# A change to a kernel

A Trainium2 kernel in raw Bass. Each change is traced through the code before it is run; then its result is given, and at the end why.

## The inputs

From the reference program:

~~~python
D_MODEL = 1024
BATCH = 1
SEQ = 512
DEPTH = 2
CHUNK = 64
Q_BLOCK = 128
EPS = 1e-6
NEG_INF = -1e30
MLA_HEADS = 8
QK_NOPE = 64
QK_ROPE = 32
V_HEAD = 64
Q_LORA = 256
KV_LORA = 128
ROPE_THETA = 10000.0
MLA_WIDTH = MLA_HEADS * V_HEAD
POOL_WINDOWS = (2, 4, 8, 16)
POOL_GROUPS = 4
POOL_GROUP_DIM = 64
POOL_WIDTH = POOL_GROUPS * POOL_GROUP_DIM
POOL_MAX_WIN = 16
SGU_BLOCK = 128
SGU_GROUPS = 4
SGU_GROUP_DIM = 64
SGU_WIDTH = SGU_GROUPS * SGU_GROUP_DIM
CONV_K = 3
CONV_WIDTH = 256
N_BRANCH = 4
D_FF = ((8 * D_MODEL + 3 * 256 - 1) // (3 * 256)) * 256
IN_SIZES = (Q_LORA, KV_LORA, QK_ROPE, POOL_WIDTH, SGU_WIDTH, SGU_WIDTH,
            CONV_WIDTH, CONV_WIDTH, CONV_WIDTH, N_BRANCH * D_MODEL)
IN_WIDTH = sum(IN_SIZES)
N_A = DEPTH // 2
N_B = DEPTH - N_A
LEFT_CHUNKS = 8
BAND = (LEFT_CHUNKS + 1) * CHUNK
PAD = LEFT_CHUNKS * CHUNK
D_RNN = D_MODEL
LRU_BLOCKS = 8
LRU_BW = D_RNN // LRU_BLOCKS
CONV_W = 4
LRU_C = 8.0
N_HEADS = 16
HEAD_DIM = D_MODEL // N_HEADS
def setup_inputs(seed=0):
    out = dict(first_inputs(seed))
    for name, value in second_inputs(seed + 1).items():
        if name != "x":
            out[name + "_2"] = value
    return out
def setup_inputs(seed=0):
    import zlib
    import numpy as np
    out = dict(_drawn_inputs(seed))
    spreads = {}
    factors = {'g_cq': 6.738,
     'g_ckv': 4.102,
     'a_norm_2': 4.298,
     'a_conv_b_2': 3.94,
     'a_b_gate_2': 8.0,
     'kv_norm_2': 8.0,
     'k_norm_2': 8.0,
     'b_norm_2': 8.0,
     'b_q_norm_2': 8.0,
     'b_rel_bias_2': 8.0}
    for name, (base, spread) in spreads.items():
        noise = np.random.default_rng([zlib.crc32(name.encode()), seed]).standard_normal(out[name].shape)
        drawn = base * np.exp(spread * noise) if base else spread * noise
        out[name] = __import__('jax').numpy.asarray(drawn.astype(out[name].dtype))
    for name, factor in factors.items():
        out[name] = (out[name] * factor).astype(out[name].dtype)
    return out
~~~

## The kernel

This version passes the check below. Parts that the changes do not touch are left out, as marked.

~~~python
import concourse.bass as bass
from concourse import mybir
from contextlib import ExitStack
F32 = mybir.dt.float32
F32R = mybir.dt.float32r
ALU = mybir.AluOpType
ACT = mybir.ActivationFunctionType
AX = mybir.AxisListType
P = 128
S = 512
D = 1024
DT = D // P
# ... lines 13 to 18 left out
UNIT = 8 * P
WSLOTS = 4
# ... lines 21 to 33 left out
QUARTERS = 4
U_AIN, U_AGATE, U_AOUT = 16, 2, DT
U_MLP = QUARTERS * 2 * DT
# ... lines 37 to 44 left out
_names += [("a_norm", 8), ("a_conv", 32), ("a_conv_b", 8), ("a_bg", 16), ("a_lam", 8), ("kv_norm", 8),
           ("k_norm", 1), ("b_norm", 8), ("q_norm", 1), ("mlp0", 8), ("mlp1", 8), ("inv_win", 2), ("eps", 1)]
# ... lines 47 to 52 left out
for _n, _t, _pe in [x for l in range(L1) for x in ((f"pre_mix{l}", 8, l > 0), (f"cq{l}", 2, False), (f"ckv{l}", 1, False),
                                                  (f"post_mix{l}", 8, False), (f"pre_ffn{l}", 8, True),
                                                  (f"post_ffn{l}", 8, False))] + [
        ("a_norm", 8, True), ("mlp0", 8, False), ("kv_norm", 8, False), ("mlp1", 8, False)]:
# ... lines 57 to 61 left out
SPLIT, SRC, _at, _src = {}, {}, 0, 0
for _n, _t, _v in [x for l in range(L1) for x in ((f"pre_mix{l}", 8, 0), (f"cq{l}", 2, 0), (f"ckv{l}", 1, 1), (f"pool{l}", 2, 0),
# ... lines 64 to 66 left out
        ("b_norm", 8, 0), ("att2", H2, 0), ("mlp_in1", 8, 0), ("mlp1", 32, 1)]:
    SPLIT[_n], SRC[_n] = _at, _src
    _at += _t
    _src += _t * _v
XDONE = {"post_mix0": 0, "post_ffn0": 8, "post_mix1": 16, "post_ffn1": 24, "a_out": 32, "mlp0": 40, "b_out": 48, "mlp1": 56}
def build(nc, xT, w_all, vecs, cossin, win_fix, pool_w, sgu_wT, sgu_b, sgu_g, bias2, outT):
# ... lines 73 to 81 left out
    KB = 1024
    X = at("X", [P, DT, S], F32, room(16 * KB))
    w_hi = at("w_hi", [P, WSLOTS, UNIT], F32R, room(WSLOTS * 4 * KB))
    ow = room(WSLOTS * 4 * KB)
    w_raw = at("w_raw", [P, WSLOTS, UNIT], F32, ow)
    w_lo = at("w_lo", [P, WSLOTS, UNIT], F32R, ow)
# ... lines 88 to 154 left out
    with ctx:
        ps = ctx.enter_context(nc.psum_tensor("ps", [P, 8, S], F32))
        def sem(n):
            return ctx.enter_context(nc.semaphore(n))
        w_loaded = [sem(f"w_loaded{i}") for i in range(WSLOTS)]
        w_hi_ready, w_lo_ready, w_used, unit_out = sem("w_hi_ready"), sem("w_lo_ready"), sem("w_used"), sem("unit_out")
        w_lo_half = sem("w_lo_half")
        consts_loaded, consts_made = sem("consts_loaded"), sem("consts_made")
        x_loaded = [sem(f"x_loaded{k}") for k in range(DT)]
        tables_loaded = sem("tables_loaded")
        layer_loaded = sem("layer_loaded")
        x_done = sem("x_done")
        sqp_ready, sq_summed = sem("sqp_ready"), sem("sq_summed")
        g_lin = sem("g_lin")
        gelu_in, cq_root = sem("gelu_in"), sem("cq_root")
        sq_ready, sq_added, ssum_ready, std_ready = sem("sq_ready"), sem("sq_added"), sem("ssum_ready"), sem("std_ready")
        src_ready = sem("src_ready")
        hi_ready = sem("hi_ready")
        lo_ready = sem("lo_ready")
        chain = sem("chain")
        a_chain = sem("a_chain")
        part_mm, out_free = sem("part_mm"), sem("out_free")
        br_mm, br_act, br_vec = sem("br_mm"), sem("br_act"), sem("br_vec")
        s_ready, max_ready, exp_done, s_free = sem("s_ready"), sem("max_ready"), sem("exp_done"), sem("s_free")
        p_ready, t_done, pt_a, pt_v, pv_done = sem("p_ready"), sem("t_done"), sem("pt_a"), sem("pt_v"), sem("pv_done")
        sig_done = sem("sig_done")
        merged, merged_hi, merged_lo = sem("merged"), sem("merged_hi"), sem("merged_lo")
        f_lin, f_act = sem("f_lin"), sem("f_act")
        lru_act, lru_vec = sem("lru_act"), sem("lru_vec")
        lru_mm, lru_sig, lru_tanh, lru_exp = sem("lru_mm"), sem("lru_sig"), sem("lru_tanh"), sem("lru_exp")
        rec_tap, lru_sq = sem("rec_tap"), sem("lru_sq")
        lru_sum, lru_root, gelu_done = sem("lru_sum"), sem("lru_root"), sem("gelu_done")
        eps_ready = sem("eps_ready")
        post_inv, post_turned = sem("post_inv"), sem("post_turned")
        hn_sq, hn_mm, hn_mean, hn_root, hn_inv, hn_row, hn_turned, hn_done = (
# ... lines 190 to 195 stand in the diff
        def f(ap):
            return ap.bitcast(F32)
        def score(j, lo, hi):
            bank, c = SCORE_AT[j]
            return ps[:, bank, c + lo:c + hi]
        def tiles_of(u):
            return (3, 0) if u % 2 == 0 else (2, 1)
        def widths(u):
            return [P * (j + 1) for j in tiles_of(u)]
        def kept(u, s, e0, n=1):
            w = widths(u)
            c = (2 * w[0] if s else 0) + e0 * w[s]
            t = early[:, u, :] if u < 2 else early2 if u == 2 else probs2[:, u % 4, :]
            return t[:, c:c + n * w[s]]
        def kept_pair(u, s):
            return kept(u, s, 0, 2).rearrange("p (e c) -> p e c", e=2)
        def of_tiles(t, m, u):
            y = t[:, m, :].rearrange("p (q c) -> p q c", c=P)
            return y[:, 0:4:3, :] if u % 2 == 0 else y[:, 1:3, :]
# ... lines 215 to 247 left out
        UM0 = UAO + U_AOUT
        UK = UM0 + U_MLP
        UVV = UK + U_K
        UQ = UVV + U_V
        UO = UQ + U_Q
        UM1 = UO + U_O
        block = ctx.enter_context(nc.Block())
        @block.sync
        def _(eng):
            eng.dma_start(V[:], vecs).then_inc(consts_loaded, 16)
            eng.dma_start(w_raw[:, 0, :], w_all[0]).then_inc(w_loaded[0], 16)
            for k in range(DT):
                eng.dma_start(X[:, k, :], xT[k * P:(k + 1) * P, :]).then_inc(x_loaded[k], 16)
            for s in range(1, WSLOTS):
                eng.dma_start(w_raw[:, s, :], w_all[s]).then_inc(w_loaded[s], 16)
            eng.dma_start(CS[:], cossin).then_inc(tables_loaded, 16)
            eng.dma_start(winfix[:], win_fix).then_inc(tables_loaded, 16)
            with eng.Fori(1, NU // WSLOTS) as i:
                for s in range(WSLOTS):
# ... lines 267 to 275 stand in the diff
            def make(ins):
                made[0] += 1
                ins.then_inc(consts_made, 1)
                eng.wait_ge(consts_made, made[0])
            make(eng.memset(ident[:], 0.0))
            make(eng.affine_select(out=ident[:], in_=ident[:], compare_op=ALU.not_equal, fill=1.0, base=0,
                                   pattern=[[-1, P]], channel_multiplier=1))
            make(eng.memset(ones[:], 1.0))
            make(eng.memset(ones64[:], 0.0))
            make(eng.memset(ones64[0:64, 0:64], 1.0))
            make(eng.memset(ones64[64:128, 64:128], 1.0))
            for rows, value, lo in ((Qh[96:128, :], 1.0, 0), (Kh[96:128, :], NEG, 64)):
                make(eng.memset(rows, value))
                make(eng.affine_select(out=rows, in_=rows, compare_op=ALU.is_ge, fill=0.0, base=-lo,
                                       pattern=[[1, S]], channel_multiplier=-P))
                make(eng.affine_select(out=rows, in_=rows, compare_op=ALU.is_ge, fill=0.0, base=lo + 63,
                                       pattern=[[-1, S]], channel_multiplier=P))
            def low(u, s):
                eng.wait_ge(w_hi_ready, u + 1)
                nc.gpsimd.tensor_tensor(w_lo[:, s, 0:UNIT // 2], w_raw[:, s, 0:UNIT // 2], f(w_hi[:, s, 0:UNIT // 2]),
                                        ALU.subtract).then_inc(w_lo_half, 1)
                nc.gpsimd.tensor_tensor(w_lo[:, s, UNIT // 2:UNIT], w_raw[:, s, UNIT // 2:UNIT], f(w_hi[:, s, UNIT // 2:UNIT]),
                                        ALU.subtract).then_inc(w_lo_ready, 1)
            with eng.Fori(0, UO // WSLOTS) as i:
                for s in range(WSLOTS):
                    low(i * WSLOTS + s, s)
            low(UO, 0)
            low(UO + 1, 1)
            for h in range(H2):
                eng.wait_ge(hi_ready, SPLIT["att2"] + h + 1)
                nc.gpsimd.tensor_tensor(of_tiles(Y_lo, h // 2, h), scaled2(h), f(of_tiles(Y_hi, h // 2, h)), ALU.subtract).then_inc(lo_ready, 1)
                if h in (4, 7):
                    low(UO + 2 + (h > 4), 2 + (h > 4))
            with eng.Fori(UO // WSLOTS + 1, NU // WSLOTS) as i:
                for s in range(WSLOTS):
                    low(i * WSLOTS + s, s)
        @block.scalar
        def _(act):
            def split_weights(u, c):
                if isinstance(u, int) and u >= NU:
                    return
                act.wait_ge(w_loaded[c % WSLOTS], (u - (c % WSLOTS)) * (16 // WSLOTS) + 16)
                nc.scalar.activation(w_hi[:, c % WSLOTS, :], w_raw[:, c % WSLOTS, :], ACT.Copy).then_inc(w_hi_ready, 1)
            def tick(u, c=None):
                split_weights(u + AHEAD, (u if c is None else c) + AHEAD)
            def norm_tile(name, src, ready, k, split, dst):
                n, b, pb, t, on_pe = NORMS[name]
                if ready is x_loaded:
                    act.wait_ge(x_loaded[k], 16)
                else:
                    act.wait_ge(ready[0], ready[1] + k + 1)
# ... lines 327 to 337 left out
            def norm(name, src, ready, d, split=None, dst=None, meanwhile=None, by_token=False, after=None):
                n, b, pb, t, on_pe = NORMS[name]
                for k in range(t):
                    norm_tile(name, src, ready, k, split, dst)
# ... lines 342 to 355 left out
            def x_tile(name, done):
                return lambda k: norm_tile(name, lambda k: X[:, k, :], (x_done, XDONE[done]), k, True, H_dst)
# ... lines 358 to 444 left out
            for l in range(L1):
# ... lines 446 to 450 left out
                if l:
                    act.wait_ge(w_used, U["win"])
                    act.wait_ge(lo_ready, SPLIT[f"conv{l - 1}"] + 2)
                    layer_tables()
                    norm(f"pre_mix{l}", lambda k: X[:, k, :], (x_done, XDONE[f"post_ffn{l - 1}"]), D, True, H_dst,
                         after=lambda k: tick(U["win"] + 1) if k == 3 else None)
                else:
                    split_weights(0, 0)
                    for k in range(DT):
                        act.wait_ge(x_loaded[k], 16)
                        nc.scalar.activation(H_hi[:, k, :], X[:, k, :], ACT.Copy, scale=v("pre_mix0", k)).then_inc(hi_ready, 1)
                    split_weights(1, 1)
                    norm("pre_mix0", lambda k: X[:, k, :], x_loaded, D, meanwhile=lambda: (tick(w0 + 1), tick(w0 + 2), layer_tables()),
# ... lines 464 to 466 left out
                norm(f"cq{l}", lambda k: A[:, k, :], (unit_out, w0), 256, True, lambda k: C_hi[:, k, :], lambda: tick(w0 + 4))
                act.wait_ge(cq_root, l + 1)
                norm(f"ckv{l}", lambda k: A[:, 2 + k, :], (unit_out, w0 + 2), 128, meanwhile=lambda: (tick(w0 + 5), tick(w0 + 6)))
# ... lines 470 to 482 left out
                for t in range(2):
                    for q in range(2):
                        r = slice(64 * q, 64 * q + 64)
# ... lines 486 to 498 left out
                for m, u in enumerate((U["ya"], U["ya"] + 1, U["ya"] + 2, None, U["ya"] + 3, None, None, None)):
                    if u is not None:
# ... lines 501 to 503 left out
                def post_square(name, u0, k):
                    norm_tile(name, lambda k: Dn[:, k, :], (unit_out, u0), k, None, None)
# ... lines 506 to 511 left out
                norm_tile(f"post_mix{l}", lambda k: ps[:, (U["out"] + k) % 4, :], (w_used, U["out"]), DT - 1, None, None)
                post_root(f"post_mix{l}")
                tick(U["ffn"])
                norm(f"pre_ffn{l}", lambda k: X[:, k, :], (x_done, XDONE[f"post_mix{l}"]), D, True, H_dst, after=lambda k: tick(U["ffn"] + 1) if k == 3 else None)
                tick(U["ffn"] + 2)
                tick(U["ffn"] + 3)
                def ffn(size, off, u0, i, ticked=0, last=False):
                    for j in range(size):
                        e = off + j + l * FT
                        for q in range(2):
                            if 2 * j + q >= ticked:
                                tick(u0 + 2 * j + q if i is None else i * 24 + (u0 + 2 * j + q), u0 + 2 * j + q)
                        e = e if i is None else i * 8 + e
# ... lines 525 to 528 left out
                    for m in range(DT):
                        tick(u0 + 2 * size + m if i is None else i * 24 + (u0 + 2 * size + m), u0 + 2 * size + m)
# ... lines 531 to 543 left out
            norm("a_norm", lambda k: X[:, k, :], (x_done, XDONE["post_ffn1"]), D, True, H_dst, after=lambda k: tick(B2 + 1) if k == 3 else None)
# ... lines 545 to 547 left out
            def gates(q):
                if q % 2:
                    act.wait_ge(w_used, U_GATE[q // 2] + 1)
# ... lines 551 to 557 left out
            def tap(k):
                act.wait_ge(unit_out, U_REC[k] + 1)
# ... lines 560 to 640 left out
            def mlp(n, U0):
                x_tile(f"mlp{n}", "b_out" if n else "a_out")(DT - 1)
                tick(U0)
                norm_root(f"mlp{n}", D)
                def quarter(i, first, last):
                    for j in range(8):
                        u = i * 16 + (U0 + j)
                        if j or not first:
                            tick(u, U0 + j)
                        act.wait_ge(w_used, u + 1)
                        nc.scalar.activation(fa[:, j % 2, :], ps[:, (U0 + j) % 4, :], ACT.Relu).then_inc(f_act, 1)
                        act.wait_ge(src_ready, i * 8 + (SRC[f"mlp{n}"] + j + 1))
                        nc.scalar.activation(Y_hi[:, j, :], XS[:, j % 2, :], ACT.Copy).then_inc(hi_ready, 1)
                    if last and n == 0:
                        tick_and_split(i * 16 + (U0 + 8), x_tile("kv_norm", "mlp0"))
                        return
                    for m in range(8):
                        tick(i * 16 + (U0 + 8 + m), U0 + 8 + m)
# ... lines 659 to 667 left out
            def head_raw(i, u, b, dst, scale):
                act.wait_ge(w_used, u + 1)
# ... lines 670 to 681 left out
            act.wait_ge(sq_added, NORMS["mlp1"][1])
# ... lines 683 to 691 left out
            for u in range(UVV + 1, UVV + 8):
                tick(u)
                if u >= UVV + 5:
                    for k in range(2 * (u - UVV - 5), 2 * (u - UVV - 5) + 2):
                        act.wait_ge(w_used, u)
                        nc.scalar.activation(H_hi[:, k, :], X[:, k, :], ACT.Copy, scale=v("b_norm", k)).then_inc(hi_ready, 1)
            act.wait_ge(w_used, UVV + 8)
            for k in (6, 7):
                nc.scalar.activation(H_hi[:, k, :], X[:, k, :], ACT.Copy, scale=v("b_norm", k)).then_inc(hi_ready, 1)
# ... lines 701 to 711 left out
            for k in range(DT):
                if k >= 2:
                    tick(UO + k)
                if k:
                    x_tile("mlp1", "b_out")(k - 1)
            mlp(1, UM1)
        @block.tensor
        def _(pe):
            MM = nc.tensor.matmul
            def three(out, wh, wl, xh, xl, start, stop):
                MM(out, wh, xh, start=start, stop=False)
                MM(out, wh, xl, start=False, stop=False)
                return MM(out, wl, xh, start=False, stop=stop)
            def unit(u, c, out, xh, xl, tiles, free, ready=None, squares=None, step=1, made=lo_ready):
                pe.wait_ge(w_lo_ready, u + 1)
                if free is not None:
                    pe.wait_ge(unit_out, free)
                s = c % WSLOTS
                for k in range(tiles):
                    if squares:
                        squares(k)
                    if ready is not None:
                        pe.wait_ge(made, ready + (step * (k + 1)))
                    m = three(out, w_hi[:, s, k * P:(k + 1) * P], w_lo[:, s, k * P:(k + 1) * P], xh(k), xl(k), k == 0, k == tiles - 1)
                m.then_inc(w_used, 1)
            def together(u0, n, xh, xl, ready, squares, wide=5, late=0):
                pe.wait_ge(w_lo_ready, u0 + n - (1 if late else 0))
                pe.wait_ge(unit_out, u0 + n - 4 - (1 if late else 0))
                def product(u, k):
                    s = u % WSLOTS
                    return three(ps[:, s, :], w_hi[:, s, k * P:(k + 1) * P], w_lo[:, s, k * P:(k + 1) * P], xh(k), xl(k), k == 0, k == DT - 1)
                def tile(k):
                    pe.wait_ge(lo_ready, ready + k + 1)
                for k in range(wide):
                    tile(k)
                    for u in range(u0, u0 + n - (1 if k < late else 0)):
                        if late and k == late and u == u0 + n - 1:
                            pe.wait_ge(w_lo_ready, u0 + n)
                            pe.wait_ge(unit_out, u0 + n - 4)
# ... lines 751 to 755 left out
                for u in range(u0, u0 + n):
# ... lines 757 to 762 left out
                    m.then_inc(w_used, 1)
            Hh, Hl = (lambda k: H_hi[:, k, :]), (lambda k: H_lo[:, k, :])
            Yh, Yl = (lambda k: Y_hi[:, k, :]), (lambda k: Y_lo[:, k, :])
            Mh, Ml = (lambda k: M_hi[:, k, :]), (lambda k: M_lo[:, k, :])
            def gemm(u0, n, xh, xl, tiles=8):
                for u in range(u0, u0 + n):
                    unit(u, u, ps[:, u % 4, :], xh, xl, tiles, u - 3 if u >= 4 else None)
# ... lines 770 to 819 left out
            def scores(u):
# ... lines 821 to 825 left out
                for s, j in enumerate(tiles_of(u)):
                    for e in range(2):
                        r = slice(64 * e, 64 * e + 64)
# ... lines 829 to 856 left out
            def o_tile(k):
                s = UO % WSLOTS
                if k == 0:
                    pe.wait_ge(w_lo_ready, UO + 1)
                    pe.wait_ge(s_free, H2)
                pe.wait_ge(lo_ready, SPLIT["att2"] + 2 * (k + 1))
                return three(ps[:, s, :], w_hi[:, s, k * P:(k + 1) * P], w_lo[:, s, k * P:(k + 1) * P], Y_hi[:, k, :], Y_lo[:, k, :], k == 0, k == DT - 1)
# ... lines 864 to 884 left out
            def project(l, u, o, keys):
                pe.wait_ge(w_lo_ready, u + 1)
                s = u % WSLOTS
                for out, c, tiles in ((o, 0, (0, 1)), (o + 1, 2 * P, (2,)))[:1 + keys]:
                    if o:
                        freed(l, out)
                    for n, k in enumerate(tiles):
                        c0 = c + n * P
                        m = three(ps[:, bank(out), :], w_hi[:, s, c0:c0 + P], w_lo[:, s, c0:c0 + P], C_hi[:, k, :], C_lo[:, k, :], n == 0, n == len(tiles) - 1)
                    m.then_inc(w_used if c or not keys else part_mm, 1)
            def slot(l, h):
# ... lines 896 to 901 left out
                else:
                    pe.wait_ge(unit_out, first_units(l)["slots"] - 1)
# ... lines 904 to 914 left out
                pe.wait_ge(w_lo_ready, u + 1)
                if h == 0:
                    pe.wait_ge(lo_ready, SPLIT[f"conv{l}"] + 2)
                for y in range(3):
                    freed(l, O["y"][y])
                    for n in range(2):
                        c0 = (2 * y + n) * P
                        m = three(ps[:, bank(O["y"][y]), :], w_hi[:, u % 4, c0:c0 + P], w_lo[:, u % 4, c0:c0 + P],
                                  Y_hi[:, 4 + 2 * y + n, :], Y_lo[:, 4 + 2 * y + n, :], n == 0, n == 1)
                    m.then_inc(w_used if y == 2 else part_mm, 1)
                if h < H1 - 1:
                    project(l, U["qk"], O["q"], h % 2)
                if h % 2:
                    pe.wait_ge(pt_a, g + 1)
                    pe.wait_ge(pt_v, g + 1)
                    if h > 1:
                        pe.wait_ge(lo_ready, SPLIT[f"att{l}"] + h // 2)
                    values(h - 1)
                gate(0)
            def attended(l):
                for q in range(U_YA):
                    u = first_units(l)["ya"] + q
                    pe.wait_ge(w_lo_ready, u + 1)
                    for e in range(2):
                        o = YA0 + 2 * q + e
                        freed(l, o)
                        for k in range(4):
                            if q == 0 and e == 0:
                                pe.wait_ge(lo_ready, SPLIT[f"att{l}"] + k + 1)
                            c0 = (4 * e + k) * P
                            m = three(ps[:, bank(o), :], w_hi[:, u % 4, c0:c0 + P], w_lo[:, u % 4, c0:c0 + P], Y_hi[:, k, :], Y_lo[:, k, :], k == 0, k == 3)
                        m.then_inc(w_used if e else part_mm, 1)
# ... lines 947 to 950 left out
            for l in range(L1):
                U = first_units(l)
                w0 = U["win"]
                if l:
                    together(w0, 3, Hh, Hl, SPLIT[f"pre_mix{l}"], square_sum(f"pre_mix{l}"))
                    gemm(w0 + 3, 2, Hh, Hl)
                else:
                    unit(w0, w0, ps[:, w0 % 4, :], Hh, Hl, 8, None, SPLIT[f"pre_mix{l}"])
# ... lines 959 to 965 left out
                pe.wait_ge(unit_out, w0 + 8)
# ... lines 967 to 975 left out
                for g in (0, 1, 3, 2):
                    r = slice(64 * (g % 2), 64 * (g % 2) + 64)
# ... lines 978 to 981 left out
                for g in range(4):
                    r = slice(64 * (g % 2), 64 * (g % 2) + 64)
# ... lines 984 to 987 left out
                pe.wait_ge(lo_ready, SPLIT[f"pool{l}"] + 2)
# ... lines 989 to 991 left out
                pe.wait_ge(w_lo_ready, u + 1)
                pe.wait_ge(out_free, N_OUT1 * l + 2)
                for i in range(4):
                    t = slice(i * P, (i + 1) * P)
                    o = ps[:, bank(2 + i), :]
                    MM(o, C_hi[:, 2, t], w_hi[:, u % 4, 0:S], start=True, stop=False)
                    MM(o, C_hi[:, 2, t], w_lo[:, u % 4, 0:S], start=False, stop=False)
                    m = MM(o, C_lo[:, 2, t], w_hi[:, u % 4, 0:S], start=False, stop=True)
                m.then_inc(w_used, 1)
# ... lines 1001 to 1007 left out
                together(U["ffn"], 3, Hh, Hl, SPLIT[f"pre_ffn{l}"], square_sum(f"pre_ffn{l}"))
                def ffn(size, u0, i, e, first=0):
                    for j in range(first, 2 * size):
                        u = u0 + j if i is None else i * 24 + (u0 + j)
                        unit(u, u0 + j, ps[:, (u0 + j) % 4, :], Hh, Hl, 8, u - 3)
                    for m in range(8):
                        c = u0 + 2 * size + m
                        u = c if i is None else i * 24 + c
                        unit(u, c, ps[:, c % 4, :], Yh, Yl, size, u - 3, (e if i is None else i * 8 + e) if m == 0 else None)
                ffn(8, U["ffn"], 0, SPLIT[f"ffn{l}"], 3)
                ffn(8, U["ffn"], 1, SPLIT[f"ffn{l}"])
                ffn(6, U["ffn"] + 48, None, SPLIT[f"ffn{l}"] + 16)
                post_norm(2 * l + 1, f"post_ffn{l}")
            together(B2, 3, Hh, Hl, SPLIT["a_norm"], square_sum("a_norm"))
            def rec_unit(k):
                unit(U_REC[k], U_REC[k], ps[:, (B2 + k) % 4, :], Hh, Hl, 8, B2 + k - 3)
            def gelu_unit(n):
                if n < 4:
                    pe.wait_ge(unit_out, U_REC[4 + (n - B2) % 4] + 1)
# ... lines 1027 to 1029 left out
            def gates(q):
                u = U_GATE[q // 2]
                pe.wait_ge(w_lo_ready, u + 1)
# ... lines 1033 to 1035 left out
                    pe.wait_ge(std_ready, NORMS["a_norm"][0] + 1)
                    pe.wait_ge(src_ready, SRC["rec"] + 4)
                for n in (2 * q, 2 * q + 1):
                    pe.wait_ge(lo_ready, SPLIT["rec"] + n + 1)
                    for e in range(2):
                        c0 = (2 * (n % 4) + e) * P
                        m = three(ps[:, 4 + 2 * (n % 2) + e, :], w_hi[:, u % 4, c0:c0 + P], w_lo[:, u % 4, c0:c0 + P], Y_hi[:, n, :], Y_lo[:, n, :], True, True)
                m.then_inc(w_used if q % 2 else lru_mm, 1)
            for k in (3, 4, 5):
                rec_unit(k)
            gates(0)
            rec_unit(6)
            gates(1)
            rec_unit(7)
            gelu_unit(0)
            gates(2)
            gelu_unit(1)
            gates(3)
            for n in range(2, DT):
# ... lines 1055 to 1062 stand in the diff
                        if first and j == 0:
# ... lines 1064 to 1073 stand in the diff
                if i:
                    pe.wait_ge(hn_mean, i)
                else:
                    pe.wait_ge(eps_ready, 1)
                for j in range(4):
                    m = MM(ps[:, 7, 2 * j:2 * j + 2], SQ[:, i % 2, j * P:(j + 1) * P], ones64[:, 0:P:HD2], start=True, stop=True)
                m.then_inc(hn_mm, 1)
            def head_turn(i):
                pe.wait_ge(hn_row, i + 1)
                if i:
                    pe.wait_ge(hn_done, i)
                for j in range(4):
                    m = nc.tensor.transpose(ps[:, 6, j * P:(j + 1) * P], XS[:, 0, j * P:(j + 1) * P], ident[:])
                m.then_inc(hn_turned, 1)
            def between(i, at=4):
                def one(k):
                    if k == at:
                        if i % 8 >= 2:
                            head_turn(i - 2)
# ... lines 1093 to 1095 left out
            unit(UK, UK, ps[:, UK % 4, :], Hh, Hl, 8, UK - 3, SPLIT["kv_norm"])
# ... lines 1097 to 1106 left out
            for half in range(2):
                for q in range(4):
                    u = UVV + 4 * half + q
                    pe.wait_ge(w_lo_ready, u + 1)
                    if q == 0:
                        if half == 0:
# ... lines 1113 to 1115 left out
                    for k in range(2):
                        wh, wl = w_hi[:, u % 4, k * S:(k + 1) * S], w_lo[:, u % 4, k * S:(k + 1) * S]
                        if half == 0 and k == 1 and q < 2:
# ... lines 1119 to 1123 left out
                        for i in range(4):
                            t = slice(i * P, (i + 1) * P)
                            first, last = q == 0 and k == 0, q == 3 and k == 1
                            o = ps[:, V_BANK[half][i], :]
                            MM(o, H_hi[:, 2 * q + k, t], wh, start=first, stop=False)
                            MM(o, H_hi[:, 2 * q + k, t], wl, start=False, stop=False)
                            m = MM(o, H_lo[:, 2 * q + k, t], wh, start=False, stop=last)
                    m.then_inc(w_used, 1)
            for t in range(8):
                if t == 0:
                    pe.wait_ge(unit_out, UVV + 4)
                elif t == 1:
                    pe.wait_ge(unit_out, UVV + 8)
                else:
                    pe.wait_ge(hn_sq, 8 + t - 1)
                unit(UQ + t, UQ + t, ps[:, 4 + t % 2, :], Hh, Hl, 8, None, SPLIT["b_norm"] if t == 0 else None, squares=between(8 + t))
# ... lines 1140 to 1148 left out
            o_tile(7).then_inc(w_used, 1)
            gemm(UO + 1, DT - 1, Yh, Yl)
            mlp(1, UM1)
        @block.vector
        def _(dve):
# ... lines 1154 to 1159 left out
            def looped(n, per, body):
                base = links[0]
                with dve.Fori(0, n) as i:
# ... lines 1163 to 1170 left out
            def out_of(u):
                dve.sem_inc(unit_out, 1)
            def add_squares(name, k):
# ... lines 1174 to 1177 left out
                else:
                    i = VE.tensor_tensor(ACC[:], ACC[:], SQ[:, (b + k) % 2, :], ALU.add)
# ... lines 1180 to 1185 left out
            def lo_gain(split, k, src, gain, hi, lo):
                dve.wait_ge(hi_ready, SPLIT[split] + k + 1)
                VE.scalar_tensor_tensor(lo, src, gain, f(hi), ALU.mult, ALU.subtract).then_inc(lo_ready, 1)
                dve.wait_ge(lo_ready, SPLIT[split] + k + 1)
            def x_lo(split, gain, k):
                lo_gain(split, k, X[:, k, :], v(gain, k), H_hi[:, k, :], H_lo[:, k, :])
# ... lines 1192 to 1197 left out
            def post_norm(p, name, then, split):
# ... lines 1199 to 1205 left out
                for k in range(DT):
                    VE.tensor_tensor(X[:, k, :], X[:, k, :], ps[:, 4, :], ALU.add).then_inc(x_done, 1)
                    dve.wait_ge(x_done, XDONE[name] + k + 1)
# ... lines 1209 to 1212 left out
            def scaled_out(u, dst):
                dve.wait_ge(w_used, u + 1)
                VE.tensor_tensor(dst, ps[:, u % 4, :], RS[:], ALU.mult).then_inc(unit_out, 1)
                dve.wait_ge(unit_out, u + 1)
            def copy_out(u, dst):
                dve.wait_ge(w_used, u + 1)
                VE.tensor_copy(dst, ps[:, u % 4, :]).then_inc(unit_out, 1)
                dve.wait_ge(unit_out, u + 1)
            def moved(h):
# ... lines 1222 to 1225 left out
                w, hs = widths(h), slice(2 * (h // 2), 2 * (h // 2) + 2)
                link(VE.tensor_copy(kept_pair(h, 0)[:, :, 0:w[0] - 2 * P], ps[:, 0:2, S - w[0]:2 * P]))
                link(VE.scalar_tensor_tensor(kept_pair(h, 0)[:, :, w[0] - 2 * P:w[0]], ps[:, 0:2, 2 * P:S], 1.0, rel_bias[:, hs, :], ALU.mult, ALU.add))
                VE.scalar_tensor_tensor(kept_pair(h, 1), ps[:, 2:4, S - w[1]:S], 1.0, rel_bias[:, hs, 2 * P - w[1]:2 * P], ALU.mult, ALU.add).then_inc(s_free, 1)
                dve.wait_ge(s_free, h + 1)
            def maxima(h):
                g = 2 * H1 + h
                for s in range(2):
                    link(VE.tensor_reduce(st[:, g % 2, 8 + 2 * s:10 + 2 * s], kept_pair(h, s), AX.X, ALU.max))
# ... lines 1235 to 1243 left out
            def attention(heads):
                def scaled(h):
                    dve.wait_ge(pv_done, 2 * H1 + h + 1)
                    if h >= 2:
                        dve.wait_ge(lo_ready, SPLIT["att2"] + h - 1)
# ... lines 1249 to 1272 left out
            def freed(last=False):
                dve.sem_inc(out_free, 1)
                if last:
                    dve.sem_inc(unit_out, 1)
            def project(l, u, n, o, keys):
# ... lines 1278 to 1280 left out
                else:
                    dve.wait_ge(w_used, u + 1)
# ... lines 1283 to 1286 left out
                link(VE.tensor_tensor(Qh[64:96, :], Qh[64:96, :], XS[64:96, 1, :], ALU.add))
                if keys:
                    dve.wait_ge(w_used, u + 1)
# ... lines 1290 to 1292 left out
            def gate(l, h, b):
                u, o = slot_units(l, h)["g"][b], slot_outs(h)["g"][b]
                dst = G[:, b - 1, :] if b else G0[:, h, :]
                dve.wait_ge(w_used, u + 1)
# ... lines 1297 to 1299 left out
            def conv(l):
# ... lines 1301 to 1303 left out
                for t in range(2):
                    link(VE.tensor_scalar(XS[:, t, :], Zc[:, t, 2:514], V[:, cw + 4 + t:cw + 5 + t], None, ALU.mult))
                    link(VE.scalar_tensor_tensor(XS[:, t, :], Zc[:, t, 1:513], V[:, cw + 2 + t:cw + 3 + t], XS[:, t, :], ALU.mult, ALU.add))
                    link(VE.scalar_tensor_tensor(XS[:, t, :], Zc[:, t, 0:512], V[:, cw + t:cw + 1 + t], XS[:, t, :], ALU.mult, ALU.add))
                    VE.tensor_tensor(XS[:, t, :], XS[:, t, :], A[:, 14 + t, :], ALU.mult).then_inc(src_ready, 1)
                    dve.wait_ge(src_ready, SRC[f"conv{l}"] + t + 1)
            def slot(l, h):
                U, O, g = slot_units(l, h), slot_outs(h), l * H1 + h
                dve.wait_ge(s_ready, g + 1)
                for j in range(4):
                    link(VE.tensor_reduce(st[:, g % 2, 8 + j:9 + j], score(j, 0, P * (j + 1)), AX.X, ALU.max))
# ... lines 1315 to 1329 left out
                for y in range(3):
                    dve.wait_ge(sig_done, l * 4 * DT + 4 * h + y + 1)
                    if y == 2:
                        dve.wait_ge(w_used, U["bcd"] + 1)
# ... lines 1334 to 1337 left out
                    if y:
                        link(VE.tensor_tensor(Mp[:, h, :], Mp[:, h, :], XS[:, 0, :], ALU.add))
# ... lines 1340 to 1344 left out
            def attended(l):
# ... lines 1346 to 1349 left out
                for m in range(DT):
                    u = first_units(l)["ya"] + m // 2
                    dve.wait_ge(sig_done, l * 4 * DT + 4 * m + 4)
                    if m % 2:
                        dve.wait_ge(w_used, u + 1)
# ... lines 1355 to 1358 left out
                    VE.tensor_tensor(XS[:, m % 2, :], G[:, 0, :], Mp[:, m, :], ALU.add).then_inc(merged, 1)
# ... lines 1360 to 1363 left out
            def lo_of(split, k, dst, src, hi):
                dve.wait_ge(hi_ready, SPLIT[split] + k + 1)
                VE.tensor_tensor(dst, src, f(hi), ALU.subtract).then_inc(lo_ready, 1)
                dve.wait_ge(lo_ready, SPLIT[split] + k + 1)
            dve.wait_ge(consts_loaded, 16)
            for l in range(L1):
# ... lines 1370 to 1395 left out
                link(VE.tensor_tensor(Kh[64:96, :], Kh[64:96, :], XS[64:96, 1, :], ALU.add))
# ... lines 1397 to 1400 left out
                link(VE.tensor_tensor(SA[:, :, 1:528], Z[:, :, 1:528], Z[:, :, 0:527], ALU.add))
                link(VE.tensor_tensor(SB[:, :, 3:528], SA[:, :, 3:528], SA[:, :, 1:526], ALU.add))
                link(VE.tensor_tensor(SA[:, 1, 7:528], SB[:, 1, 7:528], SB[:, 1, 3:524], ALU.add))
                link(VE.tensor_tensor(SB[64:128, 1, 15:528], SA[64:128, 1, 15:528], SA[64:128, 1, 7:520], ALU.add))
                for q, W in ((0, SA), (1, SB)):
                    r = slice(64 * q, 64 * q + 64)
# ... lines 1407 to 1410 left out
                dve.sem_inc(br_vec, 1)
# ... lines 1412 to 1426 left out
                for t in range(2):
                    dve.wait_ge(hi_ready, SPLIT[f"pool{l}"] + t + 1)
                    for q in range(2):
                        r = slice(64 * q, 64 * q + 64)
# ... lines 1431 to 1434 left out
                    i.then_inc(lo_ready, 1)
                    dve.wait_ge(lo_ready, SPLIT[f"pool{l}"] + t + 1)
                take(12)
                dve.wait_ge(br_mm, 3 * l + 3)
                for t in range(2):
                    pm = ps[:, 5 + t, :].rearrange("p (n i) -> p n i", i=P)
                    bb = sgub[:, t:t + 1, :].to_broadcast([P, 4, P])
                    link(VE.tensor_tensor(XS[:, t, :].rearrange("p (n i) -> p n i", i=P), pm, bb, ALU.add))
# ... lines 1443 to 1449 left out
                dve.wait_ge(w_used, w0 + UV1 + 1)
# ... lines 1451 to 1464 left out
                def ffn(size, u0, i, off, lk, last=False):
                    st_ = 24
                    at_ = (lambda c: c) if i is None else (lambda c: i * st_ + c)
                    e_ = (lambda c: c) if i is None else (lambda c: i * 8 + c)
                    for j in range(size):
                        dve.wait_ge(w_used, at_(u0 + 2 * j + 1))
                        VE.tensor_tensor(fa[:, j % 2, :], ps[:, (u0 + 2 * j) % 4, :], RS[:], ALU.mult).then_inc(f_lin, 1)
                        dve.wait_ge(f_lin, e_(l * FT + off + j + 1))
                        dve.sem_inc(unit_out, 1)
                        dve.wait_ge(w_used, at_(u0 + 2 * j + 2))
                        dve.wait_ge(f_act, e_(l * FT + off + j + 1))
                        lk(VE.tensor_tensor(XS[:, j % 2, :], fb[:, j % 2, :], ps[:, (u0 + 2 * j + 1) % 4, :], ALU.mult))
                        dve.sem_inc(unit_out, 1)
                        VE.tensor_tensor(XS[:, j % 2, :], XS[:, j % 2, :], RS[:], ALU.mult).then_inc(src_ready, 1)
                        k0 = SPLIT[f"ffn{l}"] + off + j + 1
                        dve.wait_ge(src_ready, e_(SRC[f"ffn{l}"] + off + j + 1))
                        dve.wait_ge(hi_ready, e_(k0))
                        VE.tensor_tensor(Y_lo[:, j, :], XS[:, j % 2, :], f(Y_hi[:, j, :]), ALU.subtract).then_inc(lo_ready, 1)
                        dve.wait_ge(lo_ready, e_(k0))
                    for m in range(8):
                        c = u0 + 2 * size + m
                        dve.wait_ge(w_used, at_(c + 1))
                        if i == 0:
                            VE.tensor_copy(Dn[:, m, :], ps[:, c % 4, :]).then_inc(unit_out, 1)
                        else:
                            VE.tensor_tensor(Dn[:, m, :], Dn[:, m, :], ps[:, c % 4, :], ALU.add).then_inc(unit_out, 1)
                        dve.wait_ge(unit_out, at_(c + 1))
# ... lines 1492 to 1502 left out
                if l == 0:
                    dve.wait_ge(lru_act, 2)
                    link(VE.tensor_tensor(sp[:, 24:32], sp[:, 16:24], sp[:, 32:40], ALU.add))
# ... lines 1506 to 1510 left out
            def rec_out(k):
                dve.wait_ge(w_used, U_REC[k] + 1)
                VE.tensor_tensor(recp[:, k, 3:515], ps[:, (B2 + k) % 4, :], RS[:], ALU.mult).then_inc(unit_out, 1)
                dve.wait_ge(unit_out, U_REC[k] + 1)
                if k == 6:
                    dve.sem_inc(unit_out, 1)
            def conv(k):
                dve.wait_ge(rec_tap, k + 1)
                for j in (2, 1):
                    link(VE.scalar_tensor_tensor(tapped(k), recp[:, k, j:j + S], v("a_conv", 8 * j + k), tapped(k), ALU.mult, ALU.add))
                VE.scalar_tensor_tensor(rec[:, k, :], recp[:, k, 0:S], v("a_conv", k), tapped(k), ALU.mult, ALU.add).then_inc(src_ready, 1)
# ... lines 1522 to 1524 left out
            def gelu_out(n):
                dve.wait_ge(w_used, U_GELU[n] + 1)
                VE.tensor_tensor(gelu_g[:, n, :], ps[:, n % 4, :], RS[:], ALU.mult).then_inc(gelu_in, 1)
                dve.wait_ge(gelu_in, n + 1)
                dve.sem_inc(unit_out, 1)
                if n == 1:
                    dve.sem_inc(unit_out, 1)
# ... lines 1532 to 1535 left out
            def spread(n):
                dve.wait_ge(lru_sq, n + 1)
                VE.scalar_tensor_tensor(lru_t[:, n, :], spare(n) if n >= 4 else lru_u[:, n, :], 1.0, lru_t[:, n, :], ALU.add, ALU.mult).then_inc(lru_sum, 1)
                dve.wait_ge(lru_sum, n + 1)
            def recur(n):
# ... lines 1541 to 1543 left out
                link(VE.tensor_tensor_scan(lru_t[:, n, :], lru_r[:, n, :], drive, 0.0, ALU.mult, ALU.add))
# ... lines 1545 to 1591 left out
            recur(4)
            recur(5)
            gelu_out(5)
            product(0)
            recur(6)
            product(1)
            gelu_out(6)
            recur(7)
            product(2)
            gelu_out(7)
            for n in range(3, DT):
                product(n)
            lru_lo(7)
            def add_to_x(u, k, name):
                dve.wait_ge(w_used, u + 1)
                VE.tensor_tensor(X[:, k, :], X[:, k, :], ps[:, u % 4, :], ALU.add).then_inc(x_done, 1)
                dve.wait_ge(x_done, XDONE[name] + k + 1)
                dve.sem_inc(unit_out, 1)
            for k in range(8):
# ... lines 1611 to 1616 stand in the diff
                    for j in range(8):
                        dve.wait_ge(f_act, i * 8 + (L1 * FT + n * 32 + j + 1))
                        dve.sem_inc(unit_out, 1)
                        k0 = SPLIT[f"mlp{n}"] + j + 1
                        lk(VE.tensor_tensor(fb[:, 0, :], fa[:, j % 2, :], RS[:], ALU.mult))
                        VE.tensor_tensor(XS[:, j % 2, :], fb[:, 0, :], fb[:, 0, :], ALU.mult).then_inc(src_ready, 1)
                        dve.wait_ge(src_ready, i * 8 + (SRC[f"mlp{n}"] + j + 1))
                        dve.wait_ge(hi_ready, i * 8 + k0)
                        VE.tensor_tensor(Y_lo[:, j, :], XS[:, j % 2, :], f(Y_hi[:, j, :]), ALU.subtract).then_inc(lo_ready, 1)
                        dve.wait_ge(lo_ready, i * 8 + k0)
                def body(i, lk):
                    ups(i, lk)
                    for m in range(8):
                        c = U0 + 8 + m
                        dve.wait_ge(w_used, i * 16 + (c + 1))
                        VE.tensor_tensor(X[:, m, :], X[:, m, :], ps[:, c % 4, :], ALU.add).then_inc(unit_out, 1)
                        dve.wait_ge(unit_out, i * 16 + (c + 1))
# ... lines 1634 to 1640 stand in the diff
            mlp(0, UM0)
            dve.wait_ge(std_ready, NORMS["kv_norm"][0] + 1)
            e2 = hn[:, 3, :].rearrange("p (j n) -> p j n", n=2)
            for q in range(2):
                i = VE.tensor_scalar(e2[:, :, q:q + 1], ps[:, 7, 0:4].rearrange("p (j n) -> p j n", n=1), EPS / D, EPS * EPS, ALU.mult, ALU.add)
                if q == 0:
                    link(i)
            i.then_inc(eps_ready, 1)
            dve.wait_ge(eps_ready, 1)
            link(VE.reciprocal(st[:, 0, 8:12], st[:, 1, 8:12]))
            def head_mean(i):
                dve.wait_ge(hn_mm, i + 1)
                VE.scalar_tensor_tensor(hn[:, 0, :], ps[:, 7, 0:8], 1.0 / HD2, hn[:, 3, :], ALU.mult, ALU.add).then_inc(hn_mean, 1)
                dve.wait_ge(hn_mean, i + 1)
            def head_inverse(i):
                dve.wait_ge(hn_root, i + 1)
                if i:
                    dve.wait_ge(hn_row, i)
                VE.reciprocal(hn[:, 2, :], hn[:, 1, :]).then_inc(hn_inv, 1)
                dve.wait_ge(hn_inv, i + 1)
            def head_scaled(i, dst, gain):
# ... lines 1662 to 1664 left out
                dve.sem_inc(unit_out, 1)
# ... lines 1666 to 1681 left out
            for q in range(4):
                hs = slice(4 * q, 4 * q + 4)
                link(VE.tensor_tensor(rel_bias[:, hs, :], rel_bias[:, hs, :], far[:, hs, None].to_broadcast([P, 4, 2 * P]), ALU.subtract))
            link(VE.memset(rel_bias[0:64, :, 192:256], NEG))
            def v_out(half):
                for q in range(3):
                    dve.sem_inc(unit_out, 1)
                for i_ in range(4):
                    link(VE.tensor_scalar(V2[:, i_, half * S:(half + 1) * S], ps[:, V_BANK[half][i_], :], st[:, 0, 8 + i_:9 + i_], None, ALU.mult))
                dve.sem_inc(unit_out, 1)
            dve.wait_ge(w_used, UVV + 4)
# ... lines 1693 to 1695 left out
            dve.wait_ge(w_used, UVV + 8)
# ... lines 1697 to 1713 left out
            for k in range(8):
                add_to_x(UO + k, k, "b_out")
                add_squares("mlp1", k)
                x_lo("mlp_in1", "mlp1", k)
            mlp(1, UM1)
def lay_out(inp):
# ... lines 1720 to 1722 left out
    def cols(c):
        return slice(c, c + P)
# ... lines 1725 to 1779 left out
    def mlp(l):
        for q in range(QUARTERS):
# ... lines 1782 to 1785 left out
    mlp(0)
    for m in range(DT):
        unit(column(inp["w_kv_2"], cols(m * P)))
    for half in range(2):
        for q in range(4):
            unit(column(inp["w_kv_2"], slice(D + half * S, D + (half + 1) * S), range(2 * q, 2 * q + 2)))
# ... lines 1792 to 1795 left out
    mlp(1)
# ... lines 1797 to 1801 left out
    for l in range(L1):
# ... lines 1803 to 1805 left out
        put(f"mlp{l}", inp["mlp_norm_2"][l])
# ... lines 1807 to 1818 left out
    for half in range(2):
        for t in range(2):
            win = (2, 4, 8, 16)[2 * t + half]
            fix[64 * half:64 * half + 64, t] = win / np.minimum(np.arange(16) + 1, win)
# ... lines 1823 to 1830 left out
def kernel(**inputs):
# ... lines 1832 to 1837 left out
    out = nc.dram_tensor("outT", (D, S), F32, kind="ExternalOutput").ap()
    build(nc, *args, out)
    r = run_bass_kernel_spmd(nc, [arrays], core_ids=[0])
    return np.ascontiguousarray(r.results[0]["outT"].T)[None]
~~~

## The check

Each version is built for the chip and then run in the instruction-level simulator with its race detector on. The run must end, and the outputs must be finite and agree with the reference within bounds. A version can fail by a data race, a semaphore race, a deadlock, NaN or inf, wrong values, a read of memory that it has not written, or a refusal by the build. The simulator fills memory that was never written with NaN and refuses most reads of bytes that still belong to an earlier tile.

## Change 1, to the kernel above

~~~diff
--- before.py
+++ after.py
@@ -190,6 +190,7 @@
             sem("hn_sq"), sem("hn_mm"), sem("hn_mean"), sem("hn_root"), sem("hn_inv"), sem("hn_row"), sem("hn_turned"), sem("hn_done"))
         inv_ready, scaled_done = sem("inv_ready"), sem("scaled_done")
         bias_loaded = sem("bias_loaded")
+        half_mm, half_done = sem("half_mm"), sem("half_done")
         stored = sem("stored")
         def v(name, k=0, n=1):
             return V[:, VCOL[name] + k:VCOL[name] + k + n]
@@ -267,9 +268,11 @@
                     eng.wait_ge(w_used, i * WSLOTS + (s - WSLOTS + 1))
                     eng.dma_start(w_raw[:, s, :], w_all[bass.ds(i * WSLOTS + s, 1)].rearrange("o p n -> (o p) n")).then_inc(w_loaded[s], 16)
             for k in range(DT):
-                eng.wait_ge(x_done, XDONE["mlp1"] + k + 1)
-                eng.dma_start(outT[k * P:(k + 1) * P, :], X[:, k, :]).then_inc(stored, 16)
-            eng.wait_ge(stored, 16 * DT)
+                for half in range(2):
+                    t = slice(half * 256, half * 256 + 256)
+                    eng.wait_ge(half_done, 2 * k + half + 1)
+                    eng.dma_start(outT[k * P:(k + 1) * P, t], X[:, k, t]).then_inc(stored, 16)
+            eng.wait_ge(stored, 32 * DT)
         @block.gpsimd
         def _(eng):
             made = [0]
@@ -1055,8 +1058,22 @@
                 gelu_unit(n)
             together(UAO, 3, Yh, Yl, SPLIT["lru"], None, late=1)
             gemm(UAO + 3, DT - 3, Yh, Yl)
+            def unit_by_halves(u, xh, xl, tiles, free, ready=None):
+                pe.wait_ge(w_lo_ready, u + 1)
+                pe.wait_ge(unit_out, free)
+                s = u % WSLOTS
+                for half in range(2):
+                    t = slice(half * 256, half * 256 + 256)
+                    for k in range(tiles):
+                        if ready is not None and half == 0:
+                            pe.wait_ge(lo_ready, ready + k + 1)
+                        m = three(ps[:, u % 4, t], w_hi[:, s, k * P:(k + 1) * P], w_lo[:, s, k * P:(k + 1) * P],
+                                  xh(k)[:, t], xl(k)[:, t], k == 0, k == tiles - 1)
+                    if half == 0:
+                        m.then_inc(half_mm, 1)
+                m.then_inc(w_used, 1)
             def mlp(n, U0):
-                def quarter(i, first):
+                def quarter(i, first, halves=False):
                     for j in range(8):
                         unit(i * 16 + (U0 + j), U0 + j, ps[:, (U0 + j) % 4, :], Hh, Hl, 8, i * 16 + (U0 + j - 3),
                              SPLIT[f"mlp_in{n}"] if first and j == 0 else None)
@@ -1064,10 +1081,15 @@
                             norm(f"mlp{n}")
                     for m in range(8):
                         c = U0 + 8 + m
+                        if halves:
+                            unit_by_halves(i * 16 + c, Yh, Yl, 8, i * 16 + (c - 3), None if m else i * 8 + SPLIT[f"mlp{n}"])
+                            continue
                         unit(i * 16 + c, c, ps[:, c % 4, :], Yh, Yl, 8, i * 16 + (c - 3), None if m else i * 8 + SPLIT[f"mlp{n}"])
                 quarter(0, True)
-                with pe.Fori(1, QUARTERS) as i:
+                with pe.Fori(1, QUARTERS if n == 0 else QUARTERS - 1) as i:
                     quarter(i, False)
+                if n:
+                    quarter(QUARTERS - 1, False, True)
             mlp(0, UM0)
             def head_sums(i):
                 pe.wait_ge(hn_sq, i + 1)
@@ -1611,6 +1633,16 @@
                 add_to_x(UAO + k, k, "a_out")
                 add_squares("mlp0", k)
                 x_lo("mlp_in0", "mlp0", k)
+            def add_half_to_x(u, m):
+                for half in range(2):
+                    t = slice(half * 256, half * 256 + 256)
+                    if half == 0:
+                        dve.wait_ge(half_mm, m + 1)
+                    else:
+                        dve.wait_ge(w_used, u + 1)
+                    VE.tensor_tensor(X[:, m, t], X[:, m, t], ps[:, u % 4, t], ALU.add).then_inc(half_done, 1)
+                    dve.wait_ge(half_done, 2 * m + half + 1)
+                dve.sem_inc(unit_out, 1)
             def mlp(n, U0):
                 link(root(f"mlp{n}", RS[:]))
                 def ups(i, lk):
@@ -1634,7 +1666,11 @@
                 looped(QUARTERS - 1, 8, body)
                 ups(QUARTERS - 1, link)
                 for m in range(8):
-                    add_to_x(U0 + 16 * (QUARTERS - 1) + 8 + m, m, f"mlp{n}")
+                    u = U0 + 16 * (QUARTERS - 1) + 8 + m
+                    if n:
+                        add_half_to_x(u, m)
+                        continue
+                    add_to_x(u, m, f"mlp{n}")
                     if n == 0:
                         add_squares("kv_norm", m)
                         x_lo("kv_norm", "kv_norm", m)
~~~

### Trace

1. The hunks in order.
 - Semaphores: `half_mm` and `half_done` are added.
 - Sync queue: each output tile goes out as two stores of 256 columns gated by `half_done`. The final wait on `stored` is `32 * DT`.
 - PE, new helper: `unit_by_halves` writes bank `u % 4` in columns 0:256, then 256:512, with `half_mm` after the first and `w_used` after the second.
 - PE, `mlp`: the parameter `halves` is added. For n = 1 the dynamic loop runs quarters 1 and 2, and quarter 3 is emitted statically with halves for its 8 output units.
 - Vector: `add_half_to_x` reads each half of the bank and adds it into `X[:, m, t]`. It increments `half_done` per half and `unit_out` once.
 - Vector, `mlp`: the last 8 adds of n = 1 use this helper instead of `add_to_x`.

2. Stores against adds. The sync queue waits `half_done >= 2 * k + half + 1`. For k = 0 the waits are 1 and 2, for k = 4 they are 9 and 10, for k = 7 they are 15 and 16. The vector queue makes increments m = 0 half 0 (value 1), half 1 (value 2), up to m = 7 half 1 (value 16). Each value has a single producer in order, because `dve.wait_ge(half_done, 2 * m + half + 1)` follows each add. The store of X columns 0:256 may overlap the add into 256:512 of the same tile, which are different bytes. This pairing is sound.

3. The removed `x_done` increments. `add_to_x` for mlp1 used to raise `x_done` from 56 to 64. The printed reader of those values on another queue was `eng.wait_ge(x_done, XDONE["mlp1"] + k + 1)`, and the diff removes it. The other printed waits use `XDONE` of earlier norms, at most `b_out` at 48 + 8 = 56. No printed wait is stranded.

4. The total of `stored`. Sixteen DMAs each add 16, giving 256, and `32 * DT` = 32 * 8 = 256. Only the full total is waited for, so intermediate mixtures of completions do not matter.

5. Loop counts on PE for n = 1. `quarter(0, True)`, then `pe.Fori(1, QUARTERS - 1)` gives i = 1, 2, then `quarter(QUARTERS - 1, False, True)` gives i = 3. That is four quarters, as before. For n = 0 the bounds stay 1 to 4. On the vector side `looped(QUARTERS - 1, 8, body)` covers i = 0, 1, 2, then `ups(QUARTERS - 1, link)` and the eight final adds. The halves line up with the quarter that uses the new helper.

6. Unit numbers. PE passes `i * 16 + c` with i = 3 and c = UM1 + 8 + m, so u = UM1 + 56 + m. Vector uses `U0 + 16 * (QUARTERS - 1) + 8 + m` = UM1 + 56 + m. The weight slot and bank come from `u % 4` in the helper; the old line used `c % 4`, and 48 is a multiple of 4, so both agree.

7. Deadlock question over `unit_out`. PE waits `free` = u - 3 for each unit. For m = 0 that is UM1 + 53, met by the `ups` increments of quarter 3 (j up to 4). For m = 3 it is UM1 + 56, met by quarter 3's eight `ups`. For m = 4 it is UM1 + 57, which needs the add of m = 0. That add waits `half_mm >= 1` and `w_used >= UM1 + 57`, both raised by unit m = 0, already issued. At m = 7 it needs the adds through m = 3. There is no cycle, and a bank is not rewritten by the unit four later before its add has ended.

8. Operand readiness. At m = 0, `ready` = 24 + `SPLIT["mlp1"]`, and `ready + k + 1` is waited for k = 0..7 when `half == 0`. The second half reads the same `Y_hi` and `Y_lo` tiles, already waited for on the same queue. Later units read them too. The weights are held until `w_used`, which the last matmul of the second half raises; `m` at that point is that matmul. Refill of the slot is therefore not early.

9. Accumulation across the halves. The first half runs k = 0..7, 24 matmuls, with start on the first. The second half begins with `start=True` in the same bank. The Trainium skill, in PSUM — Partial Sum Buffer, says that such a matmul clears the written bits of the whole 2 KiB bank in the quadrants it writes, but leaves the data. The first group is already finished and gets no further matmul, so its 256 columns keep their sums. The second group then overwrites and accumulates in columns 256:512. No wrong sum arises here, and every read column has been written.

10. Who touches the bank between the halves? At the end of the first half, PE executes `m.then_inc(half_mm, 1)` and goes straight on to half 1 with no wait: the only waits inside the loop are under `half == 0`. So the 24 matmuls of the second half write `ps[:, u % 4, 256:512]` on all 128 partitions. The vector queue wakes at `dve.wait_ge(half_mm, m + 1)` and executes `VE.tensor_tensor(X[:, m, t], X[:, m, t], ps[:, u % 4, t], ALU.add)` with t = 0:256, the same bank and the same partitions.

11. Does anything order these two? For m = 0, `half_mm` becomes 1, and the vector queue was finished with `ups` of quarter 3 (PE waited for its last `lo_ready` before the final k of the first half). So vector is ready to read just as PE starts the second half. The next sync point is `w_used >= u + 1`, only after all 24 second-half matmuls, and it guards the second add, not the first. PE waits for nothing from vector before unit m = 4. Overlap is not just possible; it is the purpose of the split.

12. Are disjoint columns enough? The same page of the Trainium skill says a PE write and a VectorE read of one bank and one quadrant at the same time collide, even at disjoint columns of the bank, and that the guard must be per bank and quadrant, not per address. Both accesses span all four quadrants. A bank holds 512 fp32 values, and both halves lie in one bank. So the pair is an unordered bank conflict, and later units repeat the pattern.

13. Could the old order have had this? In the old code `add_to_x` waited `w_used >= u + 1`, after the last matmul of the bank, and PE rewrote the bank only after `unit_out`. In the printed quarter loops every bank changes hands whole. The new code is the departure.

14. Legality. The new add has one PSUM input and one SBUF input, and writes fp32 to SBUF. The matmul outputs are 256 columns in one bank. The stores move 1 KiB rows. Nothing here suggests a refusal by the build.

15. Weighing. The counts, the units and the accumulation are consistent, so neither a hang nor wrong sums are expected. The one fault is the vector read of columns 0:256 while PE writes columns 256:512 of the same bank, with no semaphore between them. The forecast is a PSUM bank conflict at the first output unit of the last mlp quarter. The remaining doubt is whether the detector judges PSUM by bank or by bytes.

Verdict before the run: it fails with a data race (chance of passing: 22 in 100).

### Result

The version failed with a data race.

~~~text
PsumBankConflict: PSUM bank conflict (core 0): DVE READ(ps) and the earlier PE WRITE(ps) both use PSUM bank 0, partitions 0-31, and nothing orders them: the earlier instruction is PE instruction #11808 and engine DVE is only synchronized with PE instructions through #11789.
Prior Instruction I-15213 :  PE Matmult out=[dt.float32@ps_set+256:[[4096, 128], [1, 256]]] in=[dt.float32r@Y_hi_66_set+3328:[[5120, 128], [1, 256]], dt.float32r@w_hi_50_set+768:[[4096, 128], [1, 128]]] start_tensor_calc=False stop_tensor_calc=False tile_size=(128, 128) tile_position=(0, 0) 
Current Instruction I-20228 : DVE TensorTensor wait:S[half_mm]>=1 out=[dt.float32@X_49_set:[[4096, 128], [1, 256]]] in=[dt.float32@X_49_set:[[4096, 128], [1, 256]], dt.float32@ps_set:[[4096, 128], [1, 256]]] op=AluOpType.add  update:S[half_done]++1
~~~

## Trying a fix

Steps 10 to 12 found this. The DVE add, let go by `half_mm` at PE #11789, reads bank 0; #11808 is the nineteenth matmul after it, second half, k = 6, at `ps_set+256`. The repair needs separate banks; banks 4 to 7 are idle in this quarter.

~~~diff
--- before.py
+++ after.py
@@ -1068,5 +1068,5 @@
                         if ready is not None and half == 0:
                             pe.wait_ge(lo_ready, ready + k + 1)
-                        m = three(ps[:, u % 4, t], w_hi[:, s, k * P:(k + 1) * P], w_lo[:, s, k * P:(k + 1) * P],
+                        m = three(ps[:, 4 * half + u % 4, t], w_hi[:, s, k * P:(k + 1) * P], w_lo[:, s, k * P:(k + 1) * P],
                                   xh(k)[:, t], xl(k)[:, t], k == 0, k == tiles - 1)
                     if half == 0:
@@ -1641,5 +1641,5 @@
                     else:
                         dve.wait_ge(w_used, u + 1)
-                    VE.tensor_tensor(X[:, m, t], X[:, m, t], ps[:, u % 4, t], ALU.add).then_inc(half_done, 1)
+                    VE.tensor_tensor(X[:, m, t], X[:, m, t], ps[:, 4 * half + u % 4, t], ALU.add).then_inc(half_done, 1)
                     dve.wait_ge(half_done, 2 * m + half + 1)
                 dve.sem_inc(unit_out, 1)
~~~

The first add reads bank `u % 4` while PE fills bank `4 + u % 4`. Both banks return to PE four units later, behind the same `unit_out` wait. The new risk is an older reader of banks 4 to 7; the attention and the norm likely end before the `lo_ready` increments that PE awaits in this quarter. No count changes. A fault in left-out lines remains possible, but a pass is likely. Chance of passing: 90 in 100.

The patched version passed the check.

The pass confirms that moving the second half to `4 * half + u % 4`, in matmul and add alike, removes the conflict; the patched version was not run on a chip. The patch cures the fault, and the split stores and the overlap stay, at the price of four more banks. That "banks 4 to 7 are idle" leans partly on left-out lines; the printed quarter uses only banks 0 to 3. The changed lines show no other such place. "The repair needs separate banks" is too strong: a wait for `w_used` before the first add would also remove the conflict, but it would give up the overlap.

## Why change 1 failed

The rule is on the Trainium skill's page PSUM — Partial Sum Buffer: a TensorE write and a VectorE read of one bank and quadrant at the same time collide, disjoint columns included. Before the change, `w_used` came after the bank's last matmul and let the only add go, so the bank changed hands whole. By the page, an overlap on a chip would bring error 1004 and, mostly, wrong data in the read; this was not run on a chip.

The trace in hindsight. The forecast was right, by the right cause. Steps 10 to 12 decided it: no wait after `half_mm`, then the rule by bank and quadrant.

Step 11 is false in "PE waits for nothing from vector before unit m = 4". `pe.wait_ge(unit_out, free)` runs in every unit, for m = 1 with UM1 + 54, and vector raises `unit_out`; for m = 1 to 3 those values come from the `ups` of quarter 3. The true fact is that PE waits for none of the eight adds before m = 4, so the conclusion stands.

The doubt in step 15, bank or bytes, is settled for the checker: it reports the bank for disjoint columns.

To carry over. When a change lets two of TensorE, VectorE and ScalarE access PSUM without an order between them, check that the accesses lie in different banks or in different 32-partition quadrants, or add a wait that orders them; disjoint columns of one bank do not separate them.
